# A change to a kernel

A Trainium2 kernel in raw Bass for eight cores. Each change is traced through the code before it is run; then its result is given, and at the end why.

## The inputs

From the reference program:

~~~python
D_MODEL = 1024
BATCH = 16
SEQ = 2048
DEPTH = 2
HEAD_DIM = 64
MIX_WIDTH = D_MODEL
N_GROUPS = 4
GROUP_WIDTH = MIX_WIDTH // N_GROUPS
NSA_HEADS = GROUP_WIDTH // HEAD_DIM
NSA_BRANCHES = 3
CMP_LEN = 32
CMP_STRIDE = 16
CMP_HIDDEN = 128
SLC_BLOCK = 64
SLC_TOP = 8
NSA_WINDOW = 512
CONV_K = 3
SWA_HEADS = GROUP_WIDTH // HEAD_DIM
SWA_KV_HEADS = 2
SWA_WINDOW = 128
POOL_WINDOWS = (2, 4, 8, 16)
POOL_DIM = GROUP_WIDTH // len(POOL_WINDOWS)
D_FF = 128 * ((8 * D_MODEL // 3 + 127) // 128)
Q_BLOCK = 128
EPS = 1e-6
NEG = -1e30
FORCE = 1e4
ATTN_SCALE = HEAD_DIM ** -0.5
SPLIT_SIZES = (
    NSA_HEADS * HEAD_DIM,
    HEAD_DIM, HEAD_DIM,
    HEAD_DIM, HEAD_DIM,
    HEAD_DIM, HEAD_DIM,
    NSA_HEADS * NSA_BRANCHES,
    GROUP_WIDTH, GROUP_WIDTH, GROUP_WIDTH,
    SWA_HEADS * HEAD_DIM,
    SWA_KV_HEADS * HEAD_DIM, SWA_KV_HEADS * HEAD_DIM,
    GROUP_WIDTH,
)
IN_WIDTH = sum(SPLIT_SIZES)
kernel_name = 'hymba_style_hybrid_nsa_conv_swa_pool'
def setup_inputs(seed: int = 0) -> dict:
    key = jax.random.key(seed)
    keys = iter(jax.random.split(key, 40))
    L, D = DEPTH, D_MODEL
    def nrm(shape, scale):
        return scale * jax.random.normal(next(keys), shape, jnp.float32)
    def gain(shape):
        return 1.0 + nrm(shape, 0.1)
    return {
        'x': nrm((BATCH, SEQ, D), 1.0),
        'ffn1_norm': gain((L, D)),
        'ffn1_w1': nrm((L, D, D_FF), D ** -0.5),
        'ffn1_w3': nrm((L, D, D_FF), D ** -0.5),
        'ffn1_w2': nrm((L, D_FF, D), D_FF ** -0.5),
        'mix_norm': gain((L, D)),
        'w_in': nrm((L, D, IN_WIDTH), D ** -0.5),
        'nsa_q_norm': gain((L, HEAD_DIM)),
        'nsa_kc_norm': gain((L, HEAD_DIM)),
        'nsa_ks_norm': gain((L, HEAD_DIM)),
        'nsa_kw_norm': gain((L, HEAD_DIM)),
        'cmp_pos_k': nrm((L, CMP_LEN, HEAD_DIM), 0.1),
        'cmp_w1_k': nrm((L, CMP_LEN * HEAD_DIM, CMP_HIDDEN), (CMP_LEN * HEAD_DIM) ** -0.5),
        'cmp_w2_k': nrm((L, CMP_HIDDEN, HEAD_DIM), CMP_HIDDEN ** -0.5),
        'cmp_pos_v': nrm((L, CMP_LEN, HEAD_DIM), 0.1),
        'cmp_w1_v': nrm((L, CMP_LEN * HEAD_DIM, CMP_HIDDEN), (CMP_LEN * HEAD_DIM) ** -0.5),
        'cmp_w2_v': nrm((L, CMP_HIDDEN, HEAD_DIM), CMP_HIDDEN ** -0.5),
        'conv_w': nrm((L, CONV_K, GROUP_WIDTH), CONV_K ** -0.5),
        'swa_q_norm': gain((L, HEAD_DIM)),
        'swa_k_norm': gain((L, HEAD_DIM)),
        'swa_sinks': nrm((L, SWA_HEADS), 0.5),
        'pool_w': nrm((L, len(POOL_WINDOWS), POOL_DIM, POOL_DIM), POOL_DIM ** -0.5),
        'pool_scale': gain((L, GROUP_WIDTH)),
        'group_norm': gain((L, MIX_WIDTH)),
        'w_out': nrm((L, MIX_WIDTH, D), MIX_WIDTH ** -0.5),
        'ffn2_norm': gain((L, D)),
        'ffn2_w1': nrm((L, D, D_FF), D ** -0.5),
        'ffn2_w3': nrm((L, D, D_FF), D ** -0.5),
        'ffn2_w2': nrm((L, D_FF, D), D_FF ** -0.5),
    }
~~~

## The kernel

This version passes the check below. Parts that the changes do not touch are left out, as marked.

~~~python
import heapq
import numpy as np
from contextlib import ExitStack
import concourse.bass as bass
import concourse.mybir as mybir
from concourse.bass_utils import run_bass_kernel_spmd
F32 = mybir.dt.float32
BF16 = mybir.dt.bfloat16
F16 = mybir.dt.float16
AF = mybir.ActivationFunctionType
ALU = mybir.AluOpType
AX = mybir.AxisListType
# ... lines 13 to 21 left out
class Tile:
    __slots__ = ("pool", "nparts", "kind", "lastw", "readers", "ops", "slot", "left", "end", "acc", "accd", "prev", "name", "oi", "span")
    def __init__(self, pool, nparts=1, kind="", name=""):
        self.pool, self.nparts, self.kind, self.name = pool, nparts, kind, name
        self.lastw = [None] * nparts
        self.readers = [[] for _ in range(nparts)]
# ... lines 28 to 30 left out
        self.end = 0.0
# ... lines 32 to 34 left out
class Op:
    __slots__ = ("i", "eng", "fn", "dur", "deps", "sdeps", "tiles", "wtiles", "tbl", "dma", "prio", "n", "succ", "ready",
                 "start", "end", "pos", "waits", "inc", "clock", "sem", "semv", "need_inc", "extra", "lat", "memw")
# ... lines 38 to 48 left out
LAT = {"pe": 0.30, "act": 0.22, "dve": 0.22, "pool": 0.30, "sp": 0.2}
class Graph:
    def __init__(self, nc, pools):
        self.nc = nc
        self.ops = []
# ... lines 54 to 59 stand in the diff
        if pool is not None:
            self.tiles.append(t)
        return t
    def op(self, eng, fn, reads=(), writes=(), dur=0.1, tbl=None, dma=0, after=(), prio=None, lat=0.0):
        o = Op()
        o.i = len(self.ops)
        o.eng, o.fn, o.dur, o.tbl, o.dma, o.lat = eng, fn, dur, tbl, dma, lat
# ... lines 67 to 81 left out
        for t, ps in rl:
# ... lines 83 to 85 left out
        for t, ps in wl:
# ... lines 87 to 91 left out
        for t, ps in rl:
# ... lines 93 to 95 left out
        for t, ps in wl:
# ... lines 97 to 103 left out
        seen = []
# ... lines 105 to 114 left out
    def schedule(self, verbose=True):
# ... lines 116 to 147 left out
        bw = 0.0
# ... lines 149 to 169 left out
        def try_alloc(o, tnow):
# ... lines 171 to 215 left out
            for P in self.pools.values():
                if o.prio in P.want or P.name in moved:
                    P.want.discard(o.prio)
                    if P.blocked:
                        requeue(P, tnow)
            return True
        tnow = 0.0
        while done < N:
            if not ev:
# ... lines 225 to 228 left out
                print({e: (sorted(x[1] for x in avail[e])[:5], freeat[e], tnow) for e in engs})
                raise RuntimeError("scheduler deadlock")
            tnow, _, e, fr = heapq.heappop(ev)
            if fr is not None:
# ... lines 233 to 235 left out
                if P.blocked:
                    requeue(P, tnow)
                continue
            if freeat[e] > tnow + 1e-9:
                continue
            pe_, av = pend[e], avail[e]
            while pe_ and pe_[0][0] <= tnow + 1e-9:
# ... lines 243 to 246 left out
            while av:
                p, i, c = heapq.heappop(av)
                if e == "act" and c.tbl is not None and c.tbl != table and tnow - c.ready < 5.0 and table is not None:
                    skipped.append((p, i, c))
                    continue
                if try_alloc(c, tnow):
                    o = c
# ... lines 254 to 260 stand in the diff
                            skipped = skipped[:k] + skipped[k + 1:]
                            break
                        skipped[k] = None
# ... lines 264 to 268 left out
            if o is None:
                if pe_:
                    heapq.heappush(ev, (max(tnow, pe_[0][0]), cnt, e, None)); cnt += 1
                continue
            o.start = tnow
            dur = o.dur
            if e == "act" and o.tbl is not None and o.tbl != table:
                table = o.tbl
                dur += 1.3
            fin = tnow + dur
# ... lines 279 to 286 stand in the diff
                o.n = -1
                while pfront < len(pel) and pel[pfront].n == -1:
                    pfront += 1
                lim = pel[pfront].i if pfront < len(pel) else N
                while late and late[0][0] <= lim:
                    _, _, q = heapq.heappop(late)
                    heapq.heappush(avail[q.eng], (q.prio, q.i, q))
                    heapq.heappush(ev, (max(tnow, freeat[q.eng]), cnt, q.eng, None)); cnt += 1
# ... lines 295 to 306 left out
            for t in o.tiles:
# ... lines 308 to 312 left out
                if o.end > t.end:
                    t.end = o.end
                if t.left == 0:
                    heapq.heappush(ev, (t.end, cnt, None, t)); cnt += 1
# ... lines 317 to 322 stand in the diff
                    heapq.heappush(pend[s.eng], (s.ready, s.i, s))
                    heapq.heappush(ev, (max(s.ready, freeat[s.eng], tnow), cnt, s.eng, None)); cnt += 1
            heapq.heappush(ev, (fin, cnt, e, None)); cnt += 1
        self.span = max(o.end for o in ops)
# ... lines 327 to 329 left out
    def emit(self, nspsem=24, npoolsem=24):
        nc = self.nc
        eng = dict(pe=nc.tensor, dve=nc.vector, act=nc.scalar, pool=nc.gpsimd, sp=nc.sync)
        known = {e: {} for e in eng}
        nsem = {"sp": nspsem, "pool": npoolsem}
        dcount = {"sp": 0, "pool": 0}
# ... lines 336 to 403 left out
        for s_, pv in lastuse.items():
            v = pv.semv - 1
            if known["sp"].get(pv.sem, 0) < pv.semv:
                nc.sync.wait_ge(sem((pv.sem, v // 120)), 16 * (v % 120 + 1))
        print("semaphores", len(sems), "waits", nwait, "incs", ecnt)
def t_act(n, ptr=False):
    return 0.20 + n * 0.00081 + (0.09 if ptr else 0.0)
def t_dve(n, fast=False):
# ... lines 412 to 425 stand in the diff
    xT = din("xT", [nseq, 128, 8, T])
    w13r = din("w13r", [L, 2, 11, 2, 128, 2048])
    w2r = din("w2r", [L, 2, 4, len(PARTS), 128, 2048])
# ... lines 429 to 440 left out
    yT = nc.dram_tensor("yT", [nseq, 128, 8, T], F32, kind="ExternalOutput").ap()
# ... lines 442 to 445 left out
    hxn = nc.dram_tensor("hxn", [nseq, 4, 8, 128, 512], F16).ap()
    s2 = nc.dram_tensor("s2", [L, 2, 4, len(PARTS), 128, 2048], F16).ap()
    with ExitStack() as es:
        sb = lambda n, s, d: es.enter_context(nc.sbuf_tensor(n, list(s), d))
        M1 = sb("M1", [128, N1 * 520], F16)
        M2 = sb("M2", [128, N2 * 1024], F16)
        MM = sb("MM", [128, NM * 1024], F16)
        MW = sb("MW", [128, NW * 3584], F16)
        M4 = sb("M4", [128, N4 * 2048], F16)
        MS = sb("MS", [128, NS * 64], F32)
# ... lines 456 to 469 left out
        MSTRICT, MCAUS = CB[:, 256:384], CB[:, 384:512]
        MPAIR = CB[:, 256:512]
        g = Graph(nc, {"1": N1, "2": N2, "W": NW, "m": NM, "4": N4, "s": NS, "ps": 8})
        op, tile = g.op, g.tile
        fix = lambda n: tile(None, name=n)
        kGN, kCF, kCB, kCSEL, kID, kEPS = [fix(n) for n in ("GN", "CF", "CB", "CSEL", "ID", "EPS")]
        kPRM = [fix("PRM") for _ in range(L)]
        kPRB = [fix("PRB") for _ in range(L)]
        kHTOK = [fix("H") for _ in range(L)]
        kHIN = [[fix("H") for _ in range(15)] for _ in range(L)]
        kHOUT = [[fix("H") for _ in range(8)] for _ in range(L)]
        kXN = [[[fix("XN") for _ in range(8)] for _ in range(4)] for _ in range(nseq)]
        kSINK = [fix("SINK") for _ in range(L)]
        kPB = [fix("PB") for _ in range(L)]
        kVCA = [fix("VCA") for _ in range(2)]
        kKCN = [fix("KCN") for _ in range(2)]
        kY = [[[fix("Y") for _ in range(4)] for _ in range(8)] for _ in range(nseq)]
        k13 = [[[[fix("s13") for _ in range(2)] for _ in range(11)] for _ in range(2)] for _ in range(L)]
        k2 = [[[[fix("s2") for _ in range(len(PARTS))] for _ in range(4)] for _ in range(2)] for _ in range(L)]
        def p1(t):
            return M1[:, t.slot * 520:(t.slot + 1) * 520]
# ... lines 491 to 502 left out
        def p4(t):
            return M4[:, t.slot * 2048:(t.slot + 1) * 2048]
        def pss(t):
            return MS[:, t.slot * 64:(t.slot + 1) * 64]
        def ps(t):
            return PS[t.slot]
        def bank(kind="full"):
            return tile("ps", 1, kind)
        def mmk(out, lhsT, rhs, start, stop):
            return lambda e: e.matmul(out(), lhsT=lhsT(), rhs=rhs(), start=start, stop=stop, skip_group_check=True)
        op("dve", lambda e: e.memset(EPSB[:], EPS), writes=[kEPS], dur=0.1)
        op("sp", lambda e: e.dma_start(out=GN[:], in_=fnorm), writes=[kGN], dur=0.45, dma=24e3)
# ... lines 515 to 546 left out
        def rstd(bk, rs, scale, n=512):
# ... lines 548 to 580 left out
        def wload(l, fi, which, q, j):
# ... lines 582 to 584 left out
            w = 512 if which == "13" else PARTS[j] * 128
            if w == 512:
                op("sp", lambda e: e.dma_start(out=pw(t)[:, 0:2048], in_=src), reads=[key], writes=[(t, (0, 1, 2, 3))], dur=0.45, dma=524288)
            else:
                op("sp", lambda e: e.dma_start(out=pw(t)[:, 0:2048].rearrange("p (b c) -> p b c", c=512)[:, :, 0:w],
# ... lines 590 to 593 left out
        def ffn_operands(s, u, l, fi, src):
            xb = [[tile("1") for _ in range(2)] for _ in range(8)]
            for hf in range(2):
                norm(s, 2 * u + hf, l, 0 if fi == 0 else 2, [xb[kc][hf] for kc in range(8)], src)
            B = {}
            for k in range(4):
                B["11", k], B["12", k], B["21", k], B["22", k] = xb[k][0], xb[k][1], xb[k + 4][0], xb[k + 4][1]
            for k in range(4):
                tops(B, k)
            return B
        def tops(B, k):
            t3, t2, t4 = tile("1"), tile("1"), tile("1")
            b11, b12, b21, b22 = (B[n, k] for n in ("11", "12", "21", "22"))
# ... lines 607 to 610 left out
            B["t1", k], B["t2", k], B["t3", k], B["t4", k] = b12, t2, t3, t4
        def prod(bk, w, pos, B, n, k0, nk, start, stop):
            def f(e):
                for j in range(nk):
                    r = e.matmul(ps(bk)[:], lhsT=pw(w)[:, pos * 512 + j * 128:pos * 512 + (j + 1) * 128],
                                 rhs=p1(B[n, k0 + j])[:, 0:512], start=start and j == 0, stop=stop and j == nk - 1,
                                 skip_group_check=True)
                return r
            return op("pe", f, reads=[(w, pos)] + [B[n, k0 + j] for j in range(nk)], writes=[bk], dur=t_mm(nk, 512))
# ... lines 620 to 626 stand in the diff
                if first.get("copy") is not None and i < 4:
                    first["copy"](s, u, 2 * i)
                    first["copy"](s, u, 2 * i + 1)
                if bg:
                    bg.pop(0)()
# ... lines 632 to 634 left out
                for m in range(2):
                    a.append(bank()); e_.append(None); b.append(None); c.append(None)
                def pr(m, p, bk, start=True):
                    pos, n = PROD[p]
                    return prod(bk, W[m], pos, B, n, 0, 4, start, True)
                for m in range(2):
                    pr(m, 1, a[m])
                    e_[m] = bank()
                    pr(m, 5, e_[m])
                    b[m] = bank("seed")
# ... lines 645 to 647 left out
                for m in range(2):
                    pr(m, 6, b[m], False)
                    c[m] = bank("seed")
                    seed(c[m], b[m])
                for m in range(2):
                    pr(m, 2, a[m], False)
                sl = [tile("1") for _ in range(4)]
                h = [tile("1") for _ in range(4)]
                c12 = [tile("1") for _ in range(2)]
                c22 = [tile("1") for _ in range(2)]
# ... lines 658 to 674 left out
                for m in range(2):
                    pr(m, 7, b[m], False)
# ... lines 677 to 679 left out
                for m in range(2):
                    pr(m, 3, c[m], False)
# ... lines 682 to 684 left out
                for m in range(2):
                    pr(m, 4, b[m], False)
# ... lines 687 to 690 left out
            def dcq(i, G):
                W = [(j, mk("2", i, j)) for j in G]
                def pr2(p, bk, start=True):
                    pos, n = PROD[p]
                    for j, w in W:
                        prod(bk, w, pos, H, n, sum(PARTS[:j]), PARTS[j], start and j == G[0], j == G[-1])
                def evac_act(bk, dc, hf):
# ... lines 698 to 700 left out
                    accum(o, dc, hf)
                def evac_dve(bk, dc, hf):
                    o = tile("2")
                    op("dve", lambda e: e.scalar_tensor_tensor(out=p2f(o), in0=ps(bk)[:], scalar=0.5, in1=p2f(eS2), op0=ALU.mult, op1=ALU.add),
                       reads=[bk, eS2], writes=[o], dur=t_dve(512))
                    accum(o, dc, hf)
# ... lines 707 to 713 stand in the diff
                eS2 = tile("2")
                op("act", lambda e: e.activation(out=p2f(eS2), in_=ps(e2)[:], func=AF.Copy, scale=0.5), reads=[e2], writes=[eS2], dur=0.6)
                pr2(6, b, False)
                c = bank("seed"); seed(c, b)
# ... lines 718 to 720 left out
                evac_dve(b, i + 4, 1)
                pr2(3, c, False)
                evac_dve(c, i, 1)
# ... lines 724 to 730 stand in the diff
                    yield
                if k == 11:
                    nxt()
                for i in range(4):
                    dcq(i, G)
                    if bg:
                        bg.pop(0)()
# ... lines 738 to 741 left out
        def mix_scratch(l):
            r = []
            for k in range(15):
                r.append(lambda k=k: op("pool", lambda e: e.dma_start(out=hin[l, k], in_=winr[l, k]), writes=[kHIN[l][k]], dur=0.8, dma=600e3))
                if k == 0:
                    r.append(lambda: op("pool", lambda e: e.dma_start(out=htok[l], in_=wtokr[l]), writes=[kHTOK[l]], dur=0.8, dma=1200e3))
            for k in range(8):
                r.append(lambda k=k: op("pool", lambda e: e.dma_start(out=hout[l, k], in_=woutr[l, k]), writes=[kHOUT[l][k]], dur=0.8, dma=600e3))
            return r
        def proj(l, name, xn, bk):
            t = tile("m")
            k = WIN_T.index(name)
            op("sp", lambda e: e.dma_start(out=pm(t), in_=hin[l, k]), reads=[kHIN[l][k]], writes=[t], dur=0.45, dma=262144)
            def f(e):
                for kc in range(8):
                    r = e.matmul(ps(bk)[:], lhsT=pm(t)[:, kc * 128:(kc + 1) * 128],
                                 rhs=p1(xn[kc])[:, 0:512], start=kc == 0, stop=kc == 7, skip_group_check=True)
                return r
            op("pe", f, reads=[t] + xn, writes=[bk], dur=t_mm(8, 512))
        def mixer(s, l):
            KV = tile("4", 4)
            for c in range(4):
                xn = [tile("1") for _ in range(8)]
                norm(s, c, l, 1, xn, yT)
                bk = bank()
                proj(l, "kvc", xn, bk)
                op("act", lambda e, c=c, bk=bk: e.copy(out=p4(KV)[:, c * 512:(c + 1) * 512], in_=ps(bk)[:]),
                   reads=[bk], writes=[(KV, c)], dur=0.57)
                for kc in range(8):
                    op("sp", lambda e, c=c, kc=kc, x=xn[kc]: e.dma_start(out=hxn[s, c, kc], in_=p1(x)[:, 0:512]), reads=[xn[kc]],
                       writes=[kXN[s][c][kc]], dur=0.45, dma=131072)
                yield
            st = dict(V=[None] * 4, CV=[None] * 4, CK=[None] * 4, KS=[None] * 4, KW=[None] * 4, zt=[None, None], dt=[None, None])
            compress(s, l, KV)
            yield
            for c in range(4):
                yield from chunk(s, l, c, st)
        def compress(s, l, KV):
            sp_ = s % 2
            cw = [tile("1") for _ in range(8)]
            for k in range(8):
                op("pool", lambda e, k=k: e.dma_start(out=p1(cw[k])[:, 0:512], in_=cw1r[l, k]), writes=[cw[k]], dur=0.8, dma=262144)
            if s == 0:
                for hf in range(2):
                    bp = bank("part")
                    pr = slice(hf * 64, hf * 64 + 64)
                    def fb(e, bp=bp, pr=pr):
                        for ll in range(32):
                            r = e.matmul(ps(bp)[:, 0:1], lhsT=p1(cw[ll // 4])[pr, (ll % 4) * 128:(ll % 4 + 1) * 128],
                                         rhs=PRB[l][pr, ll:ll + 1], start=ll == 0, stop=ll == 31, skip_group_check=True)
                        return r
                    op("pe", fb, reads=cw + [kPRB[l]], writes=[bp], dur=3.2)
                    op("act", lambda e, bp=bp, hf=hf: e.copy(out=PBIAS[l][:, hf:hf + 1], in_=ps(bp)[:, 0:1]), reads=[bp], writes=[kPB[l]], dur=0.2)
# ... lines 795 to 811 stand in the diff
                                                                 bias=PBIAS[l][:, bc]),
                   reads=[bk, kPB[l]], writes=[X], dur=0.4)
                op("dve", lambda e, X=X, X2=X2: e.tensor_tensor(out=p2f(X2)[:, 0:127], in0=p2f(X)[:, 0:127], in1=p2f(X)[:, 0:127], op=ALU.mult),
# ... lines 815 to 828 left out
            b1, b2, b3 = bank("part"), bank("part"), bank("part")
            op("pe", lambda e: e.matmul(ps(b1)[:, 0:127], lhsT=PRB[l][:, 32:160], rhs=p1(hk[0])[:, 0:127], start=True, stop=True, skip_group_check=True),
# ... lines 831 to 833 left out
            op("pe", lambda e: e.matmul(ps(b2)[:, 0:127], lhsT=BD64B, rhs=p1b(sq)[:, 0:127], start=True, stop=True, skip_group_check=True),
# ... lines 835 to 839 left out
            op("pe", lambda e: e.matmul(ps(b3)[0:127, 0:64], lhsT=p1(hk[1])[:, 0:127], rhs=PRB[l][:, 160:224], start=True, stop=True, skip_group_check=True),
               reads=[kPRB[l], hk[1]], writes=[b3], dur=0.1)
            op("act", lambda e: e.copy(out=VCA[sp_][0:127, 0:64], in_=ps(b3)[0:127, 0:64]), reads=[b3], writes=[kVCA[sp_]], dur=0.3)
        def qknorm(bk):
            sq, b2, rs = tile("1"), bank(), tile("2")
            op("act", lambda e: e.activation(out=p1b(sq)[:, 0:512], in_=ps(bk)[:], func=AF.Square), reads=[bk], writes=[sq], dur=0.58)
            op("pe", lambda e: e.matmul(ps(b2)[:], lhsT=BD64B, rhs=p1b(sq)[:, 0:512], start=True, stop=True, skip_group_check=True),
               reads=[kCB, sq], writes=[b2], dur=t_mm(1, 512))
            rstd(b2, rs, 1.0 / 64)
            return rs
        def nrm_out(l, bk, rs, col, p0, out, wr, part=None, w=512, rearr=None):
            pr = slice(p0, p0 + 64) if w == "h" else slice(0, 128)
            def f(e):
                i0, i1 = ps(bk)[pr, :], p2f(rs)[pr, 0:512]
                if rearr:
                    i0, i1 = i0.rearrange("p (b t) -> p b t", t=128), i1.rearrange("p (b t) -> p b t", t=128)
                return e.scalar_tensor_tensor(out=out(), in0=i0, scalar=PRM[l][pr, PCOL[col]:PCOL[col] + 1], in1=i1, op0=ALU.mult, op1=ALU.mult)
            op("dve", f, reads=[bk, rs, kPRM[l]], writes=[(wr, part)], dur=t_dve(512) + 0.06)
        def chunk(s, l, c, st):
            sp_ = s % 2
            xn = [tile("1") for _ in range(8)]
            for kc in range(8):
                op("sp", lambda e, kc=kc: e.dma_start(out=p1(xn[kc])[:, 0:512], in_=hxn[s, c, kc]), reads=[kXN[s][c][kc]],
                   writes=[xn[kc]], dur=0.45, dma=131072)
            V, CV = tile("1"), tile("1")
            st["V"][c], st["CV"][c] = V, CV
            for t in (V, CV):
                op("pool", lambda e, t=t: e.memset(p1(t)[:, 0:520].rearrange("p (k c) -> p k c", c=65)[:, :, 64:65], 1.0),
                   writes=[t], dur=0.25)
            G = smallt()
            wt = tile("W")
            op("sp", lambda e: e.dma_start(out=pw(wt)[:, 0:2144], in_=htok[l]), reads=[kHTOK[l]], writes=[wt], dur=0.45, dma=548864)
            for b in range(4):
                bk = bank("part")
                def f(e, b=b, bk=bk):
                    for kc in range(8):
                        r = e.matmul(ps(bk)[:, 0:268], lhsT=p1(xn[kc])[:, b * 128:(b + 1) * 128], rhs=pw(wt)[:, kc * 268:(kc + 1) * 268],
                                     start=kc == 0, stop=kc == 7, skip_group_check=True)
                    return r
                op("pe", f, reads=[wt] + xn, writes=[bk], dur=t_mm(8, 268))
# ... lines 880 to 883 left out
                op("act", lambda e, b=b, bk=bk: e.activation(out=pss(G)[:, b * 12:(b + 1) * 12], in_=ps(bk)[:, 256:268], func=AF.Exp, scale=-1.0),
                   reads=[bk], writes=[G], dur=0.2, tbl="le")
            op("dve", lambda e: e.tensor_scalar(out=pss(G)[:, 0:48], in0=pss(G)[:, 0:48], scalar1=1.0, scalar2=None, op0=ALU.add),
# ... lines 887 to 894 stand in the diff
            rs = qknorm(bk)
            nrm_out(l, bk, rs, "kskw", 0, lambda: p1(KS)[0:64, 0:512], KS, 0, "h")
            nrm_out(l, bk, rs, "kskw", 64, lambda: p1(KW)[0:64, 0:512], KW, 0, "h")
            yield
            Q = tile("4", 8)
            for j in range(2):
                bk = bank()
                proj(l, f"q{j}", xn, bk)
                rs = qknorm(bk)
                for k in range(2):
                    h = 2 * j + k
                    nrm_out(l, bk, rs, "q", 64 * k, lambda h=h: p4(Q)[0:64, :].rearrange("p (b h t) -> p b h t", h=4, t=128)[:, :, h, :],
                            Q, h, "h", True)
            yield
            OA, IMP = [], []
            for b in range(4):
                i = 4 * c + b
                sbk = bank("part")
                op("pe", lambda e, b=b, sbk=sbk: e.matmul(ps(sbk)[0:127, :], lhsT=KCN[sp_][0:64, 0:127], rhs=p4(Q)[0:64, b * 512:(b + 1) * 512],
                                                          start=True, stop=True, skip_group_check=True),
                   reads=[kKCN[sp_], (Q, (0, 1, 2, 3))], writes=[sbk], dur=0.25)
                et = tile("1")
                op("act", lambda e, sbk=sbk, et=et: e.activation(out=p1b(et)[0:127, 0:512], in_=ps(sbk)[0:127, :], func=AF.Exp, scale=0.125),
                   reads=[sbk], writes=[et], dur=0.58, tbl="le")
                op("pool", lambda e, et=et, i=i: e.affine_select(
                    out=p1b(et)[0:127, 0:512].rearrange("p (h t) -> p h t", t=128), in_=p1b(et)[0:127, 0:512].rearrange("p (h t) -> p h t", t=128),
                    pattern=[[0, 4], [1, 128]], compare_op=ALU.is_ge, fill=0.0, base=128 * i - 31, channel_multiplier=-16),
                   reads=[et], writes=[et], dur=1.2)
                pb = bank("part")
                def f(e, et=et, pb=pb):
                    for h in range(4):
                        r = e.matmul(ps(pb)[:, h * 97:(h + 1) * 97], lhsT=p1b(et)[0:127, h * 128:(h + 1) * 128], rhs=VCA[sp_][0:127, 0:97],
                                     start=h == 0, stop=True, skip_group_check=True)
                    return r
                op("pe", f, reads=[et, kVCA[sp_]], writes=[pb], dur=t_mm(4, 97))
                oa = tile("1")
                OA.append(oa)
                S = evac_pv(pb, 97, 0, G, b, oa, True)
                selection(pb, S, i, b, Q)
                yield
            if stop == "cmp":
                return
            for b in range(4):
                i = 4 * c + b
# ... lines 939 to 945 stand in the diff
            yield
            CQ = tile("2", 2)
            for j in range(2):
                bk = bank()
# ... lines 950 to 952 left out
            CK = tile("1")
            st["CK"][c] = CK
            bk = bank()
# ... lines 956 to 959 left out
            for b in range(4):
                i = 4 * c + b
                pb = bank("part")
                for kt in range(i + 1):
                    attn(ps, Q, b, lambda kt=kt: p1(st["KS"][kt // 4])[0:96, (kt % 4) * 128:(kt % 4 + 1) * 128],
                         [st["KS"][kt // 4], (Q, (0, 1, 2, 3, 4 + b))], 96, MCAUS if kt == i else None, st["V"][kt // 4], kt, 0, pb, kt == 0)
                evac_pv(pb, 65, 1, G, b, OA[b], False)
# ... lines 967 to 973 left out
            for b in range(4):
                swa(s, l, c, b, st, CQ, YC)
            yield
            YB = []
            for cb in range(2):
                YB.append(groupB(l, c, cb, xn, st))
                yield
            YD = []
            for cd in range(2):
                YD.append(groupD(l, c, cd, xn, st))
# ... lines 984 to 991 left out
            for dc in range(8):
                bk = bank()
                wo = tile("m")
                op("sp", lambda e, dc=dc, wo=wo: e.dma_start(out=pm(wo), in_=hout[l, dc]), reads=[kHOUT[l][dc]], writes=[wo], dur=0.45, dma=262144)
                def f(e, wo=wo, bk=bk):
                    for n, kc in enumerate(korder):
                        r = e.matmul(ps(bk)[:], lhsT=pm(wo)[:, kc * 128:(kc + 1) * 128], rhs=yap(kc), start=n == 0, stop=n == 7, skip_group_check=True)
                    return r
                op("pe", f, reads=[wo, YA, YC] + YB + YD, writes=[bk], dur=t_mm(8, 512))
                o = tile("2")
                if dc % 2:
                    op("act", lambda e, bk=bk, o=o: e.copy(out=p2f(o), in_=ps(bk)[:]), reads=[bk], writes=[o], dur=0.6)
# ... lines 1004 to 1010 stand in the diff
            sbk = bank()
            op("pe", lambda e: e.matmul(ps(sbk)[:], lhsT=kap(), rhs=p4(Q)[0:kk, b * 512:(b + 1) * 512], start=True, stop=True, skip_group_check=True),
               reads=kreads, writes=[sbk], dur=t_mm(1, 512))
            et = tile("1")
            op("act", lambda e: e.activation(out=p1b(et)[:, 0:512], in_=ps(sbk)[:], func=AF.Exp, scale=0.125), reads=[sbk], writes=[et],
               dur=0.58, tbl="le")
            if mask is not None:
                op("dve", lambda e: e.tensor_tensor(out=p1b(et)[:, 0:512].rearrange("p (h t) -> p h t", t=128),
                                                    in0=p1b(et)[:, 0:512].rearrange("p (h t) -> p h t", t=128),
                                                    in1=mask.unsqueeze(1).broadcast_to([128, 4, 128]), op=ALU.mult),
                   reads=[et, kCB], writes=[et], dur=t_dve(512, True))
            def f(e):
                for h in range(4):
                    r = e.matmul(ps(pb)[:, h * 65:(h + 1) * 65], lhsT=p1b(et)[:, h * 128:(h + 1) * 128],
                                 rhs=p1(V)[:, (kt % 4) * 130 + vi * 65:(kt % 4) * 130 + (vi + 1) * 65],
                                 start=st_ and h == 0, stop=True, skip_group_check=True)
                return r
            op("pe", f, reads=[et, V], writes=[pb], dur=t_mm(4, 65))
        def evac_pv(pb, ncol, br, G, b, oa, first_):
# ... lines 1030 to 1033 left out
            op("dve", lambda e: e.tensor_tensor(out=pss(S)[:, 8:12], in0=pss(S)[:, 4:8], in1=pss(G)[:, b * 12 + br:b * 12 + 12:3], op=ALU.mult),
               reads=[S, G], writes=[S], dur=0.2)
# ... lines 1036 to 1079 left out
            def f(e):
                for k in range(2):
                    r = e.matmul(ps(tb)[:, k * 128:(k + 1) * 128], lhsT=p1(z)[:, k * 128:(k + 1) * 128], rhs=IDH[:], start=k == 0, stop=True, skip_group_check=True)
                return r
# ... lines 1084 to 1086 left out
        def swa(s, l, c, b, st, CQ, YC):
# ... lines 1088 to 1091 left out
            for hf in range(2):
                pr = slice(hf * 64, hf * 64 + 64)
                sbk = bank("full" if i > 0 else "part")
                lo = 0 if i > 0 else 256
                def f(e, pr=pr, sbk=sbk):
                    for n, kt in enumerate(kts):
                        o = 256 if kt == i else 0
                        r = e.matmul(ps(sbk)[:, o:o + 256], lhsT=p1(st["CK"][kt // 4])[pr, (kt % 4) * 128:(kt % 4 + 1) * 128],
                                     rhs=p2(CQ)[pr, b * 256:(b + 1) * 256], start=n == 0, stop=True, skip_group_check=True)
                    return r
                op("pe", f, reads=[st["CK"][kt // 4] for kt in kts] + [CQ], writes=[sbk], dur=t_mm(len(kts), 256))
                et = tile("1")
# ... lines 1104 to 1112 left out
                def f(e, hf=hf):
                    for n, kt in enumerate(kts):
                        o = 256 if kt == i else 0
                        for a in range(2):
                            h = 2 * hf + a
                            r = e.matmul(ps(pb)[:, h * 65:(h + 1) * 65], lhsT=p1b(ets[hf])[:, o + a * 128:o + (a + 1) * 128],
                                         rhs=p1(st["CV"][kt // 4])[:, (kt % 4) * 130 + hf * 65:(kt % 4) * 130 + (hf + 1) * 65],
                                         start=hf == 0 and n == 0 and a == 0, stop=True, skip_group_check=True)
                    return r
# ... lines 1122 to 1159 left out
        def groupD(l, c, cd, xn, st):
# ... lines 1161 to 1169 left out
            for hf in range(2):
                w = POOLWIN[2 * cd + hf]
                pr = slice(hf * 64, hf * 64 + 64)
                op("dve", lambda e, w=w, pr=pr: e.tensor_tensor(out=p2f(q)[pr, w:512], in0=p2f(Z)[pr, w:512], in1=p2f(Z)[pr, 0:512 - w], op=ALU.subtract),
                   reads=[Z], writes=[(q, hf)], dur=t_dve(512))
                if dpv is None:
                    op("dve", lambda e, w=w, pr=pr: e.tensor_copy(out=p2f(q)[pr, 0:w], in_=p2f(Z)[pr, 0:w]), reads=[Z], writes=[(q, hf)], dur=0.15)
                else:
                    op("dve", lambda e, w=w, pr=pr: e.tensor_tensor(out=p2f(q)[pr, 0:w], in0=p2f(Z)[pr, 0:w], in1=pss(dpv)[pr, 16 - w:16], op=ALU.subtract),
                       reads=[Z, dpv], writes=[(q, hf)], dur=0.15)
# ... lines 1180 to 1185 left out
            b2 = bank()
            op("pe", lambda e: e.matmul(ps(b2)[:], lhsT=PRB[l][:, 224 + cd * 128:224 + (cd + 1) * 128], rhs=p1(d)[:, 0:512], start=True, stop=True, skip_group_check=True),
               reads=[d, kPRB[l]], writes=[b2], dur=t_mm(1, 512))
# ... lines 1189 to 1192 left out
        def gn_fm(l, Y, gcol):
            bk = bank()
            for k in range(2):
                sq = tile("1")
                op("act", lambda e, k=k, sq=sq: e.activation(out=p1b(sq)[:, 0:512], in_=p1(Y[k])[:, 0:512], func=AF.Square), reads=[Y[k]], writes=[sq], dur=t_act(512))
                op("pe", lambda e, k=k, sq=sq: e.matmul(ps(bk)[:], lhsT=ONESB, rhs=p1b(sq)[:, 0:512], start=k == 0, stop=k == 1, skip_group_check=True),
                   reads=[kCB, sq], writes=[bk], dur=t_mm(1, 512))
# ... lines 1200 to 1202 left out
                op("dve", lambda e, k=k: e.scalar_tensor_tensor(out=p1(Y[k])[:, 0:512], in0=p1(Y[k])[:, 0:512], scalar=PRM[l][:, PCOL[gcol] + k:PCOL[gcol] + k + 1],
                                                                in1=p2f(rs), op0=ALU.mult, op1=ALU.mult), reads=[Y[k], rs, kPRM[l]], writes=[Y[k]], dur=t_dve(512) + 0.06)
        def ycopy(s, u, i):
            t0 = u * 1024
# ... lines 1207 to 1213 stand in the diff
                fu = fresh and u == 0
                mk = (lambda w, q, j: prep(l, fi, w, q, j, True)) if fu else (lambda w, q, j: wload(l, fi, w, q, j))
                first["copy"] = ycopy if fst else None
                B = pre.pop((s, u, l, fi), None)
                if B is None:
                    B = ffn_operands(s, u, l, fi, src)
                n = (s, 1, l, fi) if u == 0 else after
                def nxt(n=n):
# ... lines 1222 to 1228 stand in the diff
                    late_consts()
        def run(*gens):
            done = [0.0] * len(gens)
            live = dict(enumerate(gens))
            while live:
                k = min(live, key=lambda k: done[k] / gens[k][1])
                n0 = len(g.ops)
                try:
                    next(live[k][0])
                except StopIteration:
                    live.pop(k)
                done[k] += sum(o.dur for o in g.ops[n0:] if o.eng == "pe")
        def preps(l, fi):
            r = []
            for q in range(11):
                for j in range(2):
                    r.append(lambda q=q, j=j: prep(l, fi, "13", q, j, False))
            for q in range(4):
                for j in range(len(PARTS)):
                    r.append(lambda q=q, j=j: prep(l, fi, "2", q, j, False))
            return r
        if not do_ffn:
            late_consts()
            for s in range(nseq):
# ... lines 1253 to 1255 left out
        if not do_ffn:
            for l in layers:
                for f in mix_scratch(l):
                    f()
        FT, MT = 400.0, 368.0
        def flush(bg):
            while bg:
                bg.pop(0)()
        for n, l in enumerate(layers):
            last = n + 1 == len(layers)
# ... lines 1266 to 1272 stand in the diff
                A = [(ffn(1, l, 0, bg, False, None), FT)] if nseq > 1 else []
            run(*([(mixer(0, l), MT)] if do_mixer else []), *A)
            A = []
            if do_ffn:
                flush(bg)
                bg = [] if last else mix_scratch(layers[n + 1]) + preps(layers[n + 1], 0)
                A = [(ffn(0, l, 1, bg, False, (1, 0, l, 1) if nseq > 1 else None), FT)]
# ... lines 1280 to 1289 stand in the diff
    return nc
def prep_inputs(inp):
    f = lambda a: np.ascontiguousarray(np.asarray(a, dtype=np.float32))
    x = f(inp["x"])
    B = x.shape[0]
    xTh = np.ascontiguousarray(x.reshape(B, T, 8, 128).transpose(0, 3, 2, 1))
# ... lines 1296 to 1301 left out
    def w2(w):
        w = f(w).reshape(L, 2, 11, 128, 2, 4, 128)
        out = np.zeros((L, 4, len(PARTS), 128, 4, 4, 128), np.float32)
        for pos, (mh, kh) in enumerate(((0, 0), (0, 1), (1, 1), (1, 0))):
            k0 = 0
            for j, n in enumerate(PARTS):
                out[:, :, j, :, pos, 0:n] = w[:, kh, k0:k0 + n, :, mh].transpose(0, 3, 2, 1, 4)
                k0 += n
        return out.reshape(L, 4, len(PARTS), 128, 2048)
    w13r = np.ascontiguousarray(np.stack([np.stack([w13(inp[f"ffn{i}_w1"]), w13(inp[f"ffn{i}_w3"])], axis=2) for i in (1, 2)], axis=1))
# ... lines 1312 to 1404 left out
~~~

## The check

Each version is built for the chip and then run in the instruction-level simulator with its race detector on. The run must end, and the outputs must be finite and agree with the reference within bounds. A version can fail by a data race, a semaphore race, a deadlock, NaN or inf, wrong values, a read of memory that it has not written, or a refusal by the build. The simulator fills memory that was never written with NaN and refuses most reads of bytes that still belong to an earlier tile.

## Change 1, to the kernel above

~~~diff
--- before.py
+++ after.py
@@ -54,6 +54,10 @@
         self.tiles = []
         self.pools = {k: Pool(k, n) for k, n in pools.items()}
         self.ahead = 900
+        self.bw = 310e3
+        self.hlat = 3.0
+        self.slat = 4.5
+        self.dslack = 2.0
         self.ahead_dma = 400
     def tile(self, pool, nparts=1, kind="", name=""):
         t = Tile(pool, nparts, kind, name)
@@ -254,7 +258,7 @@
                     break
             if o is None and skipped:
                 w = min(s[2].ready for s in skipped)
-                if tnow - w >= 1.5:
+                if tnow - w >= 1.5 - 1e-6:
                     for k, (p, i, c) in enumerate(skipped):
                         if try_alloc(c, tnow):
                             o = c
@@ -279,8 +283,8 @@
             freeat[e] = fin
             if o.dma:
                 s = max(fin + 1.2, bw)
-                bw = s + o.dma / 300e3
-                o.end = bw + 1.6 + o.lat
+                bw = s + o.dma / self.bw
+                o.end = bw + (self.hlat if e == "sp" else self.slat) + o.lat
             else:
                 o.end = fin + LAT[e] + o.lat
             if e == "pe":
@@ -317,6 +321,8 @@
             for s in o.succ:
                 s.n -= 1
                 r = o.end if s.eng != e or o.dma else (fin if e == "pe" else fin + 0.06)
+                if o.dma and not s.dma:
+                    r += self.dslack
                 if s.ready < r:
                     s.ready = r
                 if s.n == 0:
@@ -412,14 +418,14 @@
     return 0.16 + n / (1920.0 if fast else 960.0)
 def t_mm(k, n):
     return k * max(0.1, n * 0.2160 / 512)
-N1, N2, NW, N4, NS, NM = 120, 9, 5, 3, 28, 4
+N1, N2, NW, N4, NS, NM = 107, 9, 7, 3, 26, 4
 NPRM = 533
 NPRB = 480
 PCOL = dict(kskw=0, q=1, cq=2, ck=3, kc=4, conv=5, pool=11, gb=13, gd=15, sink=17, ga=21, gc=277)
 WIN_T = ("kvc", "kskw", "q0", "q1", "cq0", "cq1", "ck", "bc0", "bx0", "bb0", "bc1", "bx1", "bb1", "d0", "d1")
 A11, A12, A22, A21, S4, S1, S2 = range(7)
-PARTS = (3, 3, 3, 2)
-GROUPS = ((0, 1), (2, 3))
+PARTS = (4, 4, 3)
+GROUPS = {1: ((0, 1, 2),), 2: ((0,), (1, 2))}
 def build_program(layers=(0, 1), nseq=SEQ_PER_CORE, do_mixer=True, do_ffn=True, stop=None):
     nc = bass.Bass("TRN2", target_bir_lowering=False, dynamic_dma_scratch_size=8192)
     din = lambda n, s: nc.dram_tensor(n, list(s), F32, kind="ExternalInput").ap()
@@ -620,7 +626,7 @@
         def seed(dst, src):
             op("act", lambda e: e.copy(out=ps(dst)[:], in_=ps(src)[:]), reads=[src], writes=[dst], dur=0.57)
         PROD = {1: (A11, "11"), 2: (A12, "21"), 3: (S4, "22"), 4: (A22, "t4"), 5: (S1, "t1"), 6: (S2, "t2"), 7: (A21, "t3")}
-        def ffn_unit(s, u, l, fi, mk, bg, B, nxt):
+        def ffn_unit(s, u, l, fi, mk, bg, B, nxt, ng):
             H = {}
             def pair(i):
                 W = [mk("13", i, 0), mk("13", i, 1)]
@@ -707,7 +713,7 @@
                 def accum(o, dc, hf):
                     t0 = u * 1024 + hf * 512
                     op("pool", lambda e: e.dma_start(out=yT[s, :, dc, t0:t0 + 512], in_=p2f(o), accum_op=ALU.add),
-                       reads=[o], writes=[kY[s][dc][2 * u + hf]], dur=0.8, dma=400e3)
+                       reads=[o], writes=[kY[s][dc][2 * u + hf]], dur=0.8, dma=540e3)
                 a = bank(); pr2(1, a)
                 b = bank("seed"); seed(b, a)
                 e2 = bank(); pr2(5, e2)
@@ -724,7 +730,7 @@
                 pr2(4, b, False)
                 evac_act(b, i + 4, 0)
             k = 0
-            for G in GROUPS:
+            for G in GROUPS[ng]:
                 for _ in range(sum(PARTS[j] for j in G)):
                     pair(k)
                     k += 1
@@ -795,17 +801,19 @@
                 op("act", lambda e: e.activation(out=SINK[l][:], in_=PRM[l][:, PCOL["sink"]:PCOL["sink"] + 4], func=AF.Exp),
                    reads=[kPRM[l]], writes=[kSINK[l]], dur=0.2, tbl="le")
             hk = []
+            bks = [bank("part"), bank("part")]
+            for k in range(8):
+                def f(e, k=k):
+                    for j in range(4):
+                        ll = 4 * k + j
+                        for hf in range(2):
+                            pr = slice(hf * 64, hf * 64 + 64)
+                            r = e.matmul(ps(bks[hf])[:, 0:127], lhsT=p1(cw[k])[pr, j * 128:(j + 1) * 128],
+                                         rhs=p4(KV)[pr, ll:ll + 2017:16], start=ll == 0, stop=ll == 31, skip_group_check=True)
+                    return r
+                op("pe", f, reads=[cw[k], KV], writes=bks, dur=t_mm(8, 64))
             for hf in range(2):
-                bk = bank("part")
-                pr = slice(hf * 64, hf * 64 + 64)
-                for k in range(8):
-                    def f(e, k=k, pr=pr, bk=bk):
-                        for j in range(4):
-                            ll = 4 * k + j
-                            r = e.matmul(ps(bk)[:, 0:127], lhsT=p1(cw[k])[pr, j * 128:(j + 1) * 128],
-                                         rhs=p4(KV)[pr, ll:ll + 2017:16], start=ll == 0, stop=ll == 31, skip_group_check=True)
-                        return r
-                    op("pe", f, reads=[cw[k], KV], writes=[bk], dur=t_mm(4, 64))
+                bk = bks[hf]
                 X, X2 = tile("2"), tile("2")
                 bc = slice(hf, hf + 1)
                 op("act", lambda e, bk=bk, X=X, bc=bc: e.activation(out=p2f(X)[:, 0:127], in_=ps(bk)[:, 0:127], func=AF.Identity,
@@ -887,8 +895,9 @@
                reads=[G], writes=[G], dur=0.2)
             op("dve", lambda e: e.reciprocal(out=pss(G)[:, 0:48], in_=pss(G)[:, 0:48]), reads=[G], writes=[G], dur=0.6)
             yield
-            KS, KW = tile("1", 2), tile("1")
+            KS, KW = tile("1", 2), tile("1", 2)
             st["KS"][c], st["KW"][c] = KS, KW
+            op("pool", lambda e: e.memset(p1(KW)[64:96, 0:512], 0.0), writes=[(KW, 1)], dur=0.5)
             op("pool", lambda e: e.dma_start(out=p1(KS)[64:96, 0:512], in_=cind[:, c * 512:(c + 1) * 512]), writes=[(KS, 1)], dur=0.8, dma=65536)
             bk = bank()
             proj(l, "kskw", xn, bk)
@@ -939,7 +948,7 @@
                 pb = bank("part")
                 ks_ = list(range(max(0, i - 4), i + 1))
                 for kt in ks_:
-                    attn(ps, Q, b, lambda kt=kt: p1(st["KW"][kt // 4])[0:64, (kt % 4) * 128:(kt % 4 + 1) * 128], [st["KW"][kt // 4], (Q, (0, 1, 2, 3))], 64,
+                    attn(ps, Q, b, lambda kt=kt: p1(st["KW"][kt // 4])[0:96, (kt % 4) * 128:(kt % 4 + 1) * 128], [st["KW"][kt // 4], (Q, (0, 1, 2, 3, 4 + b))], 96,
                          MCAUS if kt == i else MSTRICT if kt == i - 4 else None, st["V"][kt // 4], kt, 1, pb, kt == ks_[0])
                 evac_pv(pb, 65, 2, G, b, OA[b], False)
                 yield
@@ -1004,7 +1013,7 @@
                 else:
                     op("dve", lambda e, bk=bk, o=o: e.tensor_copy(out=p2f(o), in_=ps(bk)[:]), reads=[bk], writes=[o], dur=0.6)
                 op("pool", lambda e, dc=dc, o=o: e.dma_start(out=yT[s, :, dc, c * 512:(c + 1) * 512], in_=p2f(o), accum_op=ALU.add),
-                   reads=[o], writes=[kY[s][dc][c]], dur=0.8, dma=400e3)
+                   reads=[o], writes=[kY[s][dc][c]], dur=0.8, dma=540e3)
                 if dc % 2:
                     yield
         def attn(ps_, Q, b, kap, kreads, kk, mask, V, kt, vi, pb, st_):
@@ -1207,7 +1216,7 @@
             op("sp", lambda e: e.dma_start(out=yT[s, :, i, t0:t0 + 1024], in_=xT[s, :, i, t0:t0 + 1024]),
                writes=[kY[s][i][2 * u], kY[s][i][2 * u + 1]], dur=0.45, dma=524288)
         pre = {}
-        def ffn(s, l, fi, bg, fresh, after):
+        def ffn(s, l, fi, bg, fresh, after, ng=2):
             fst = l == layers[0] and fi == 0
             src = xT if fst else yT
             for u in range(2):
@@ -1222,7 +1231,7 @@
                     if n is not None:
                         f1 = n[2] == layers[0] and n[3] == 0
                         pre[n] = ffn_operands(*n, xT if f1 else yT)
-                for _ in ffn_unit(s, u, l, fi, mk, [] if fu and fst else bg, B, nxt):
+                for _ in ffn_unit(s, u, l, fi, mk, [] if fu and fst else bg, B, nxt, ng):
                     first["copy"] = ycopy if fst else None
                     yield
                 if fu and fst:
@@ -1266,7 +1275,7 @@
             A = []
             if do_ffn and n == 0:
                 bg = mix_scratch(l)
-                run((ffn(0, l, 0, bg, True, (1, 0, l, 0) if nseq > 1 else None), FT))
+                run((ffn(0, l, 0, bg, True, (1, 0, l, 0) if nseq > 1 else None, 1), FT))
                 flush(bg)
             if do_ffn:
                 bg = preps(l, 1)
@@ -1280,10 +1289,10 @@
             run(*([(mixer(1, l), MT)] if do_mixer and nseq > 1 else []), *A)
             if do_ffn:
                 if nseq > 1:
-                    run((ffn(1, l, 1, bg, False, None), FT))
+                    run((ffn(1, l, 1, bg, False, None, 1), FT))
                 flush(bg)
                 if not last:
-                    run((ffn(0, layers[n + 1], 0, [], False, None), FT))
+                    run((ffn(0, layers[n + 1], 0, [], False, None, 1), FT))
         g.schedule()
         build_program.graph = g
         g.emit()
~~~

### Trace

1. The hunks in order.
- Hunks 1 to 4: `bw`, `hlat`, `slat`, `dslack` and the `1.5 - 1e-6` threshold; only modelled times in `schedule`.
- Hunk 5: `N1` 120→107, `NW` 5→7, `NS` 28→26; `PARTS` (4,4,3); `GROUPS` becomes a dict. Touches M1, MW, MS, `w2r`, `s2`, `k2`.
- `ffn_unit`, `ffn` and three `run` calls: new argument `ng`; `GROUPS[ng]`.
- Two `accum_op` DMAs into `yT`: the modelled `dma` size 400e3→540e3.
- `compress`: both halves' matmuls interleaved into two "part" banks `bks`.
- `chunk`: `KW` gets two parts; a GpSimd memset of `p1(KW)[64:96, 0:512]`.
- Window attention: contraction 64→96, reads `Q` part `4 + b`.

2. Timing constants. They change the order chosen and slot reuse times. `emit` derives waits from the graph; its body, lines 336 to 403, is left out. No dependency is removed by these hunks.

3. SBUF bytes per partition. Before: M1 120×1040 = 124800, MW 5×7168 = 35840, MS 28×256 = 7168; sum 167808. After: 107×1040 = 111280, 7×7168 = 50176, 26×256 = 6656; sum 168112. Growth is 304 bytes. The fixed tensors, lines 456 to 469, are left out, so the total cannot be formed. The paired shrinking of N1 and NS suggests a total near the limit, which leaves a small risk of refusal.

4. `PARTS` = (4,4,3) sums to 11, as (3,3,3,2) did. `w2r`, `s2` and `k2` follow `len(PARTS)`. In `w2`, `out[:, :, j, :, pos, 0:n]` has room for 4 blocks: j=0 takes k 0:4, j=1 4:8, j=2 8:11. In `wload`, `w = PARTS[j] * 128` gives 512, 512, 384. The `w == 512` branch copies `pw(t)[:, 0:2048]` whole from `src`, and for j=0,1 all four blocks per position are real data. j=2 takes the strided branch with `0:384`, the width the old code used for its 3-block parts. `prod` reads `pos * 512 + j * 128` for j < nk ≤ 4. Does `prep` handle width 512 for "2"? Its body is left out; it already serves "13" tiles, whose width in `wload` is 512.

5. The group loop. With ng=2: G=(0,) runs `pair(0..3)`, k=4, four `dcq`; G=(1,2) runs `pair(4..10)`, k=11, `nxt()`, four `dcq`. In `pr2`, `sum(PARTS[:j])` is 0, 4, 8 with lengths 4, 4, 3, so H indices 0:4, 4:8, 8:11, all made before use. `start and j == G[0]` and `j == G[-1]` mark the ends. With ng=1: eleven pairs, `nxt()`, then four `dcq` with one group. Every part is accumulated into `yT` once in either form, so the sum is the same.

6. Does `ycopy` still precede the accumulates? It runs in `pair(i)` for i < 4, copying indices 0 to 7, and the first `dcq` comes after pair 3 (ng=2) or pair 10 (ng=1). Both write `kY[s][dc][2u+hf]`, which orders them.

7. Background work. `bg.pop(0)` per unit: 11 + 8 = 19 (ng=2), 11 + 4 = 15 (ng=1). `preps` now holds 22 + 12 = 34 items, against 38. `mix_scratch` holds 24. First layer: unit 0 gets `[]`, unit 1 pops 15, `flush(bg)` issues the other 9 before the mixer. `preps(l, 1)`: `ffn(1, l, 0)` with ng=2 pops up to 38 ≥ 34, then `flush`. `mix_scratch + preps` = 58: `ffn(0, l, 1)` pops 38, `ffn(1, l, 1)` ng=1 pops the last 20, then `flush`, all before `ffn(0, next, 0)`. Every scratch writer is traced before its reader.

8. Pool "1" under ng=1: can 107 slots run out? H for 11 pairs: `h` has 4 tiles each, and if `tops` is applied as for B (3 new tiles per index) the count is about 7 × 11 = 77. `nxt()` adds B of the next unit, 16 + 12 = 28, giving 105, plus temporaries. Lines 658 to 690 are left out, so the count per pair is an estimate. Allocation happens in `try_alloc` at schedule time, blocked ops are requeued, and the guards in lines 171 to 215 are left out. ng=1 is passed only to `run` calls with no mixer beside them. With ng=2 the larger group holds 7 pairs, about 49 tiles, plus 28, beside the mixer's tiles; before it was 6 pairs with 120 slots. `raise RuntimeError("scheduler deadlock")` is possible, yet no printed line forces it.

9. Pool "W": `dcq` needs len(G) tiles, 3 at most; `pair` needs 2; `chunk` needs `wt`. Seven slots cover these. Pool "s" loses 2 of 28; its users are mostly left out.

10. `compress`. ll runs 0 to 31. Trip k=0, j=0: hf=0 writes `bks[0][:, 0:127]` from rows 0:64 with `start`, hf=1 writes `bks[1]` from rows 64:128 with `start`. Trip k=7, j=3: ll=31, `rhs` columns 31 to 31 + 126×16 = 2047, 127 elements, inside 2048. The Trainium skill, "PSUM — Partial Sum Buffer", says two row tiles writing one bank collide and that `first_mm` clears the bits of its own bank only. Here each row tile owns a bank, `writes=bks` names both, and both stay live until the two Identity activations read them, so their slots differ. Two of eight banks are needed at once. `f` binds `k` by default; `bks` is never rebound. Each bank's sum order is unchanged.

11. `KW` parts. The memset writes partitions 64:96 as `(KW, 1)`, on SBUF, legal for GpSimd, starting on a quadrant boundary. `nrm_out(..., KW, 0, "h")` writes partitions 0:64 as `(KW, 0)`. The regions are disjoint. Neighbours on GpSimd are the `V`/`CV` memsets and the `KS` DMA, all on other tiles. The attention read lists `st["KW"][kt // 4]` bare, the form already used for the two-part `KS`, so it waits on both writers. For c=1, b=0: i=4, kt 0 to 4, tiles KW[0] and KW[1], each zeroed in its own chunk.

12. `rhs=p4(Q)[0:96, b*512:(b+1)*512]`. Who writes rows 64:96 before this read? `selection(pb, S, i, b, Q)` is called for b = 0 to 3 in the loop that ends before the window loop, and receives `Q`; parts 4 to 7 of the 8-part tile have no other printed candidate. The read list names `4 + b`, so the matmul waits on that writer. The body of `selection` is left out. The selected-branch matmul reads the identical bytes under the identical part with no `selection` call in between.

13. Can 0 × Q give NaN? Only if those rows hold inf or NaN. The selected branch multiplies the same rows by `cind` rows and sums them into scores, where a non-finite entry would already poison the column, since 0 × inf is NaN and 1 × inf is inf. The rows are therefore finite, and zero weights add exactly 0: window scores are unchanged.

14. Weighing. No fault is certain. The possible ones, in order met: a space refusal from 304 bytes (step 3), then a scheduler deadlock on pool "1" (step 8). The riskiest new access is the 96-row read of `KW` and `Q`; it is closed by the memset with `writes=[(KW, 1)]` and by `(Q, (0, 1, 2, 3, 4 + b))` in the read list. The version is expected to pass.

Verdict before the run: it passes the check (chance of passing: 77 in 100).

### Result

The version failed with a data race.

~~~text
RaceCondition: Serialization hazard (Pool instruction with Q7 core 4 writing SBUF partitions 64-79 then Pool instruction with Q7 core 0 writing SBUF partitions 64-79): the earlier instruction is Pool instruction #192 and engine Pool is only synchronized with Pool instructions through #4 when the current instruction issues; two Q7 cores both reading, or both writing, the same 16 SBUF partitions at the same time can corrupt data and hang the Pool engine (seen on trn2 hardware). Make the Pool engine wait for the earlier instruction's completion before it issues the current one.
Earlier instruction:
I-4900 :  PL Memset out=[dt.float16@M1_set+9944:[[55640, 128], [65, 8]]] mode=Const constant=15360  update:S[s51]++1
Current instruction:
I-4901 :  PL Memset out=[dt.float16@M1_set+3606720:[[55640, 32], [1, 512]]] mode=Const constant=0 
~~~

## Trying a fix

The earlier instruction, I-4900, is a memset of 1.0 (constant=15360) over 128 partitions in eight columns 65 apart: the `V`/`CV` memset, which starts at partition 0, so Q7 core 4 writes partitions 64-79. The current one, I-4901, is the new `memset(p1(KW)[64:96, 0:512], 0.0)`. It starts at partition 64 and cores are counted from there, so core 0 writes 64-79. The tiles differ, so the graph has no edge between them, and Pool has waited only through #4, not #192. The change's `op("pool", ...)` line set this off. A repair needs core numbering that agrees, a wait or an explicit drain, or another engine. A wait would have to cover every full-height Pool memset and `affine_select` nearby; issuing on VectorE covers all of them. No other printed Pool compute instruction starts above partition 0.

~~~diff
--- before.py
+++ after.py
@@ -898,5 +898,5 @@
             KS, KW = tile("1", 2), tile("1", 2)
             st["KS"][c], st["KW"][c] = KS, KW
-            op("pool", lambda e: e.memset(p1(KW)[64:96, 0:512], 0.0), writes=[(KW, 1)], dur=0.5)
+            op("dve", lambda e: e.memset(p1(KW)[64:96, 0:512], 0.0), writes=[(KW, 1)], dur=t_dve(512))
             op("pool", lambda e: e.dma_start(out=p1(KS)[64:96, 0:512], in_=cind[:, c * 512:(c + 1) * 512]), writes=[(KS, 1)], dur=0.8, dma=65536)
             bk = bank()
~~~

The memset leaves Pool, so no Pool compute instruction with a shifted core numbering remains in print. `writes=[(KW, 1)]` still orders it before the window matmuls, and `nrm_out` writes other partitions, 0:64. VectorE already has a memset and cross-engine waits come from the graph. No bytes or tiles are added. The new risks are a different schedule, which could meet the deadlock over pool "1", and a second fault later in the run, in the 96-row window matmuls. Chance of passing: 84 in 100.

The patched version passed the check.

The run confirms that with the zero fill on VectorE the whole check passes, the wider window matmuls, the new pool sizes and `compress` included; the patched version was not run on a chip. The patch cures the fault: the rows are still zeroed, and Pool no longer writes them with a shifted core. No Pool ordering is added. It gives up running that fill on Pool beside VectorE work. No other printed place needs mending.

## Why change 1 failed

The rule comes from the message: two Q7 cores must not both write, or both read, the same 16 partitions at once, whatever the bytes. In the passing kernel the printed GpSimd memset and `affine_select` start at partition 0, which keeps each partition on one core. The Trainium skill, "GPSIMD Engine Reference", agrees that consecutive Pool instructions are no barrier between cores; the corruption and the hang, seen on trn2 hardware, are stated by the message.

The trace in hindsight. Step 11 reached the pair and released it: "Neighbours on GpSimd are the `V`/`CV` memsets and the `KS` DMA, all on other tiles." It assumed that disjoint bytes make two GpSimd instructions independent, and never asked which Q7 core serves which partitions. The neighbour list omitted `affine_select` as well.

Step 14 called the 96-row read the riskiest new access and left the memset's own run on Pool out of its possible faults. `writes=[(KW, 1)]` does order that read after the memset, but it does not order the memset against GpSimd instructions on unrelated tiles in the same partitions.

The counts in steps 3, 7 and 10 recount correctly. Neither the scheduler deadlock of step 8 nor the space refusal of step 3 occurred: the failing version was built, and the patched version passed with the same pool sizes.

To carry over. When two GpSimd compute instructions both write, or both read, the same 16 partitions and their operands start at different partitions, so that different Q7 cores serve those 16 partitions, check that a completion wait or an explicit drain orders the two, even where their tiles and bytes are disjoint.
